# A change to a kernel

A Trainium2 kernel in raw Bass. Each change is traced through the code before it is run; then its result is given, and at the end why.

## The inputs

From the reference program:

~~~python
D_MODEL = 1024
BATCH = 1
SEQ = 512
DEPTH = 2
GRID_W = 64
CTX_LEN = 256
N_MIXERS = 2
N_DN_LAYERS = (DEPTH + N_MIXERS - 1) // N_MIXERS
N_DA_LAYERS = DEPTH // N_MIXERS
DN_HEADS = 8
DN_DK = 128
DN_DV = 128
DN_CONV = 5
DN_CHUNK = 64
DA_HEADS = 8
DA_DIM = 64
DA_QBLOCK = 128
ROPE_BASE = 10000.0
FFN_HIDDEN = -(-(8 * D_MODEL) // (3 * 256)) * 256
DEEPNORM_ALPHA = (2.0 * DEPTH) ** 0.25
DEEPNORM_BETA = (8.0 * DEPTH) ** -0.25
LN_EPS = 1e-5
RMS_EPS = 1e-6
N_MEM = 256
HEAD_DIM = 64
SWA_HEADS = 8
SWA_KV_HEADS = 2
SWA_GROUP = SWA_HEADS // SWA_KV_HEADS
WINDOW = 128
SB_HEADS = 8
SB_BLOCK = 128
HGRN_HEAD_DIM = 128
HGRN_HEADS = D_MODEL // HGRN_HEAD_DIM
HGRN_CHUNK = 32
XA_HEADS = 4
XA_HEAD_DIM = D_MODEL // XA_HEADS
D_FF = 128 * ((8 * D_MODEL // 3 + 127) // 128)
CONV_WIDTH = 3
ROPE_THETA = 10000.0
EPS = 1e-6
N_EVEN = (DEPTH + 1) // 2
N_ODD = DEPTH // 2
SWA_Q_W = SWA_HEADS * HEAD_DIM
SWA_KV_W = SWA_KV_HEADS * HEAD_DIM
SB_W = SB_HEADS * HEAD_DIM
def setup_inputs(seed=0):
    out = dict(first_inputs(seed))
    for name, value in second_inputs(seed + 1).items():
        if name != "x":
            out[name + "_2"] = value
    return out
def setup_inputs(seed=0):
    import zlib
    import numpy as np
    out = dict(_drawn_inputs(seed))
    spreads = {}
    factors = {'ada_b': 3.438,
     'dn_norm_g': 8.0,
     'da_lambda': 8.0,
     'da_subln_g': 8.0,
     'norm_cross_2': 8.0,
     'norm_mem_2': 8.0,
     'swa_q_norm_2': 8.0,
     'swa_k_norm_2': 8.0,
     'swa_sinks_2': 31.64,
     'hgrn_o_norm_2': 6.224,
     'xa_q_norm_2': 8.0,
     'xa_k_norm_2': 8.0,
     'norm_ffn_2': 3.683,
     'ffn_conv_b_2': 3.87}
    for name, (base, spread) in spreads.items():
        noise = np.random.default_rng([zlib.crc32(name.encode()), seed]).standard_normal(out[name].shape)
        drawn = base * np.exp(spread * noise) if base else spread * noise
        out[name] = jnp.asarray(drawn.astype(out[name].dtype))
    for name, factor in factors.items():
        out[name] = (out[name] * factor).astype(out[name].dtype)
    return out
~~~

## The kernel

This version passes the check below. Parts that the changes do not touch are left out, as marked.

~~~python
import math
from contextlib import ExitStack
import numpy as np
import concourse.bass as bass
from concourse import mybir
F32 = mybir.dt.float32
I32 = mybir.dt.int32
U32 = mybir.dt.uint32
F32R = mybir.dt.float32r
ALU = mybir.AluOpType
ACT = mybir.ActivationFunctionType
AX = mybir.AxisListType
MUL, ADD, SUB, MAX, MIN = ALU.mult, ALU.add, ALU.subtract, ALU.max, ALU.min
# ... lines 14 to 23 left out
def constants():
# ... lines 25 to 50 left out
    for l in range(5):
        h = 1 << l
        m = (r // (2 * h) == q // (2 * h)) & (r // h % 2 == 1) & (q // h % 2 == 0)
        up = (r // (2 * h) == q // (2 * h)) & (r // h % 2 == 0) & (q // h % 2 == 1)
# ... lines 55 to 66 left out
SM = CO + C_MAIN
WK = SM + 1280
A_END = WK + 24880
W1 = WK + 4096
class Rehearsal:
    def wait_ge(self, sem, value):
        return self
    def then_inc(self, sem, n):
        return self
# ... lines 76 to 80 left out
class Kernel:
# ... lines 82 to 100 left out
        self.cols = self.small(0, 219)
# ... lines 102 to 106 left out
        self.H5 = self.rpair(0, 8, 512)
# ... lines 108 to 121 left out
    def wview(self, m, n, k, off=0):
        i = m % 2
        return [self.rw[:, i * 4096 + j * RS + off:i * 4096 + j * RS + off + k * n].rearrange(
            "p (k n) -> p k n", n=n) for j in range(2)]
    def at(self, *key):
        if self.rehearsing:
            return self.book.get(key, (None, 0))
        return self.book[key]
    def ps(self, *key):
        return self.pb[self.banks[key]]
class Lane:
    def __init__(self, K, name, e):
        self.K, self.name, self.e = K, name, e
        self.sem = K.sem(f"s_{name}")
        self.n, self.m, self.split, self.seen = 0, 0, 0, {}
    def wait_ge(self, sem, value):
        if value and self.seen.get(id(sem), 0) < value:
            self.seen[id(sem)] = value
            self.e.wait_ge(sem, value)
    def own(self):
        self.wait_ge(self.sem, self.n)
    def sig(self, *keys):
        self.n += 1
        self.note(*keys)
        return self.sem, 1
    def note(self, *keys):
        for key in keys:
            self.K.book[key if isinstance(key, tuple) else (key,)] = (self.sem, self.n)
    def free(self, *key):
        self.K.freed.setdefault(key, {})[self.name] = (self.sem, self.n)
# ... lines 152 to 158 left out
        for dst, src in pairs:
            self.e.dma_start(dst, src, allow_slow_non_contiguous=True).then_inc(sem, 16)
        self.K.book[key] = (sem, 16 * len(pairs))
class TensorLane(Lane):
# ... lines 163 to 165 left out
    def bank(self, *key):
        while self.ptr % 8 in self.held:
            self.ptr += 1
        i = self.ptr % 8
        self.ptr += 1
        if self.holder[i] is not None:
            for sem, value in self.K.freed.get(self.holder[i], {}).values():
                self.wait_ge(sem, value)
        self.held.add(i)
        self.holder[i], self.K.banks[key] = key, i
        return self.K.pb[i]
    def close(self, *key):
        self.held.discard(self.K.banks[key])
    def mm(self, out, l, r, start=True, stop=True):
        return self.e.matmul(out, l, r, start=start, stop=stop)
    def mm3(self, out, l, r, start=True, stop=True):
        self.e.matmul(out, l[0], r[0], start=start, stop=False)
        self.e.matmul(out, l[0], r[1], start=False, stop=False)
        return self.e.matmul(out, l[1], r[0], start=False, stop=stop)
# ... lines 185 to 187 left out
    def tile(self, *pts):
        m = self.m
        self.m += 1
        if self.K.rehearsing:
            self.K.tiles.append(pts)
        self.wait_ge(*self.K.at("lo", m))
        return m
# ... lines 195 to 202 left out
class VectorLane(Lane):
# ... lines 204 to 211 left out
    def stt(self, out, a, s, b, op0, op1):
        self.wait_ge(self.sem, self.n)
        return self.e.scalar_tensor_tensor(out=out, in0=a, scalar=s, in1=b, op0=op0, op1=op1)
# ... lines 215 to 223 left out
    def cp(self, out, a):
        self.wait_ge(self.sem, self.n)
        return self.e.tensor_copy(out, a)
# ... lines 227 to 242 left out
    def tile(self):
        K, m = self.K, self.m
        self.m += 1
        while self.split <= min(m + 1, len(K.tiles) - 1):
            t = self.split
            self.split += 1
            if t in K.raw:
                continue
            raw, (hi, lo) = K.mem(t % 2 * RS, tile_words(K.tiles[t])), K.wview(t, tile_words(K.tiles[t]), 1)
            self.wait_ge(*K.at("hi", t))
            self.tt(lo[:, 0, :], raw, hi[:, 0, :].bitcast(F32), SUB).then_inc(*self.sig(("lo", t)))
# ... lines 254 to 256 left out
    def lo(self, dst, src):
# ... lines 258 to 263 left out
    def cp(self, out, a, **kw):
        self.wait_ge(self.sem, self.n)
        return self.e.activation(out, a, ACT.Copy, **kw)
# ... lines 267 to 269 left out
    def tile(self):
        K, m = self.K, self.m
        self.m += 1
        while self.split <= min(m + 1, len(K.tiles) - 1):
            t = self.split
            self.split += 1
            if t in K.raw:
                continue
            raw, (hi, lo) = K.mem(t % 2 * RS, tile_words(K.tiles[t])), K.wview(t, tile_words(K.tiles[t]), 1)
            self.wait_ge(*K.at("landed", t))
            if t >= 2:
                self.wait_ge(*K.at("used", t - 2))
            self.cp(hi[:, 0, :], raw).then_inc(*self.sig(("hi", t)))
class PoolLane(Lane):
    def cp(self, out, a):
        self.wait_ge(self.sem, self.n)
        return self.e.tensor_copy(out, a)
# ... lines 287 to 292 left out
class SyncLane(Lane):
    def weights(self, first, end):
        K = self.K
        for t, pts in list(enumerate(K.tiles))[first:end]:
            i = t % 2
            if t >= 2:
                self.wait_ge(*K.at("used" if t - 2 in K.raw else "lo", t - 2))
            sem = K.sem(f"w_landed{i}")
            for off, src in pts:
                kn, w = src.shape[0] // 128, src.shape[1]
                dst = K.mem(i * RS + off, kn * w).rearrange("p (k n) -> p k n", n=w)
                self.e.dma_start(dst, src.rearrange("(k p) n -> p k n", p=128),
                                 allow_slow_non_contiguous=True).then_inc(sem, 16)
            K.book["landed", t] = (sem, 16 * sum(len(x) for x in K.tiles[i:t + 1:2]))
def tile_words(pts):
    off, src = pts[-1]
# ... lines 309 to 327 left out
K_C, K_CONV, K_NG, K_SUB, K_MIX, K_CROSS, K_MEM, K_FFN, K_ON, K_LB = (
# ... lines 329 to 337 left out
def act_setup(a, K):
    I = K.I
    a.load(("cond",), [(cond_rows(K)[r * 8:r * 8 + 8, :], vec(x)) for r, x in enumerate((I["c"][0], I["c_ctx"]))])
    rows = [vec(I["c"][0]), vec(I["c_ctx"])] + [vec(I["dn_conv"][0, j]) for j in range(5)]
# ... lines 342 to 347 left out
    for r in rows:
        n, done = r.shape[0], 0
        while done < n:
            half, row = divmod(at_row, 128)
# ... lines 352 to 380 left out
    ps = K.ps("cols")
# ... lines 382 to 394 left out
    for kh in range(2):
# ... lines 396 to 407 left out
        ins = p.mm(b[:, 2 * m:2 * m + 2], ada_row(K)[:, m * 128:(m + 1) * 128], K.mem(CO + 832, 2))
# ... lines 409 to 450 left out
        at = [K.scr[i, pc // 6, r, pc % 2 * 512:pc % 2 * 512 + 512].rearrange("(m n) -> m n", n=128) for r in range(2)]
# ... lines 452 to 461 left out
GROUPS = {6: ((0, 512), (512, 256)), 4: ((0, 256), (256, 256))}
class Turn:
    def __init__(self, tag, nt, scale, shift, tmp, part=8):
        self.tag, self.groups, self.scale, self.shift, self.tmp = tag, GROUPS[nt], scale, shift, tmp
        self.part = part
# ... lines 467 to 479 left out
def pe_turn(p, K, T, g, rows=None, part=0):
# ... lines 481 to 489 left out
def act_turn(a, K, T, g, part=0):
    o, n = T.groups[g]
    for j, k in T.items(g, part):
        x = T.tmp[j % 3][:, 0:n]
        if k % 3 != 2:
            scale, shift = T.columns(g, k)
            a.wait_ge(*K.at(T.tag, j))
            if j >= 3:
                a.wait_ge(*K.at(T.tag + "_lo", j - 3))
            a.act(x, K.ps(T.tag, j)[:, 0:n], ACT.Identity, scale=scale, bias=shift).then_inc(*a.sig())
# ... lines 500 to 502 left out
        a.cp(K.toks(k, o, n)[0], x).then_inc(*a.sig((T.tag + "_hi", j)))
def dve_turn(v, K, T, g, part=0):
    o, n = T.groups[g]
    for j, k in T.items(g, part):
        x = T.tmp[j % 3][:, 0:n]
        if k % 3 == 2:
            scale, shift = T.columns(g, k)
            v.wait_ge(*K.at(T.tag, j))
            v.ts(x, K.ps(T.tag, j)[:, 0:n], scale, shift, MUL, ADD).then_inc(*v.sig((T.tag + "_sc", j)))
            v.free(T.tag, j)
        v.wait_ge(*K.at(T.tag + "_hi", j))
        v.lo(K.toks(k, o, n), x).then_inc(*v.sig((T.tag + "_lo", j)))
def pe_featT(p, K, tag, src, nt, nk=8):
    n = 0
    for k in range(nk):
        for g in range(0, nt, 4):
            w = min(4, nt - g)
            b = p.bank(tag, n)
            for t in range(w):
                ins = p.tr(b[:, t * 128:(t + 1) * 128], src(g + t)[:, k * 128:(k + 1) * 128])
            ins.then_inc(*p.sig((tag, n)))
            p.close(tag, n)
            n += 1
# ... lines 526 to 538 stand in the diff
                        p.wait_ge(*K.at(*ready, k))
                    ins = p.mm3(b[:, 0:n], [x[:, k, f * 128:(f + 1) * 128] for x in w], [x[:, k, o:o + n] for x in hT],
# ... lines 541 to 548 stand in the diff
    for kh in range(2):
        m = p.tile((0, src[kh * 512:(kh + 1) * 512, :]))
        w = K.wview(m, n, 4)
        for b, t in zip(bs, tiles):
            for k in range(4):
                kk = kh * 4 + k
                if ready and t == tiles[0]:
                    p.wait_ge(*K.at(*ready, kk))
                xs = K.toks(kk, t * 128, 128) if hT is None else [x[:, kk, t * 128:(t + 1) * 128] for x in hT]
                ins = p.mm3(b[:, 0:n], xs, [x[:, k, :] for x in w], kk == 0, kk == 7)
            if kh:
                ins.then_inc(*p.sig((tag, t), ("used", m)))
                p.close(tag, t)
            elif t == tiles[-1]:
                ins.then_inc(*p.sig(("used", m)))
# ... lines 564 to 570 stand in the diff
    at = chunk_places(nt)
    return K.rpair(at[c % len(at)], 4, 768 if nt > 4 else 512)
def pe_out(p, K, tag, W, Kn, nt, ready=None, between=(), chunks=False, turn=None):
    between = dict(between)
    for c, (h, k0, kn) in enumerate(out_chunks(Kn)):
        if k0 == 0:
            bs = {}
        m = p.tile((0, W[k0 * 128:(k0 + kn) * 128, h * 512:(h + 1) * 512]))
        w = K.wview(m, 512, kn)
        last = k0 + kn == Kn
        for k, t in ([(k, t) for k in range(kn) for t in range(nt)] if c < 2 and h == 0 else
# ... lines 582 to 584 left out
            elif t == 0 and h == 0:
                if turn:
                    turn(k0 + k)
                if ready:
                    p.wait_ge(*K.at(*ready, k0 + k))
# ... lines 590 to 596 left out
            if last and k == kn - 1:
                ins.then_inc(*p.sig((tag, t, h), ("used", m), (tag + "_used", c)))
                p.close(tag, t, h)
        if not last:
            ins.then_inc(*p.sig(("used", m), (tag + "_used", c)))
        if c in between:
            between[c]()
def act_chunk(a, K, tag, c, Kn, nt, src, ready):
    h, k0, kn = out_chunks(Kn)[c]
# ... lines 606 to 608 left out
    for k in range(kn):
        a.wait_ge(*K.at(*ready, k0 + k))
        a.cp(chunk_parts(K, c, nt)[0][:, k, 0:nt * 128], src[:, k0 + k, 0:nt * 128]).then_inc(
            *a.sig((tag + "_chunk_hi", c, k)))
def dve_chunk(v, K, tag, c, Kn, nt, src):
    h, k0, kn = out_chunks(Kn)[c]
    for k in range(kn):
        v.wait_ge(*K.at(tag + "_chunk_hi", c, k))
        v.lo([x[:, k, 0:nt * 128] for x in chunk_parts(K, c, nt)], src[:, k0 + k, 0:nt * 128]).then_inc(
            *v.sig((tag + "_chunk", c, k)))
def act_out(a, K, tag, Kn, nt, src=None, ready=None, between=(), made=0, begun=0):
# ... lines 620 to 628 left out
def dve_out(v, K, tag, Kn, nt, src=None, gate=None, between=(), after=None, made=0, have=None, begun=0,
            old=None):
    between, end = dict(between), len(out_chunks(Kn))
    for c, (h, k0, kn) in enumerate(out_chunks(Kn)):
# ... lines 633 to 639 left out
        if k0 + kn == Kn:
            for t in range(nt):
# ... lines 642 to 648 left out
                else:
# ... lines 650 to 653 left out
                    v.stt(xs, was, ALPHA, tmp, MUL, ADD).then_inc(*v.sig((tag + "_x", t, h)))
                if after:
                    after(t, h)
def pair_of(K, base, n=1024):
# ... lines 658 to 661 left out
    g.load(key, [(pair_of(K, base)[r], K.scr[i, which, r].partition_broadcast(128)) for r in range(nr)])
# ... lines 663 to 693 left out
def act_ln_root(a, K, tag, t):
    a.root(ln_tmp(K, t)[2], (tag, t))
# ... lines 696 to 702 left out
def dve_ln_after(v, K, tag, T):
    first = group_tiles(T, 0)
# ... lines 705 to 734 left out
def swiglu_order(nt):
    order = [(up, up, f, o, n) for o, n in GROUPS[nt] for up in range(2) for f in range(2)]
    segs = GROUPS[6][:1 + (nt > 4)]
# ... lines 738 to 744 left out
def pe_swiglu(p, K, tag, i, nt, T, rows):
    order, tiles = swiglu_order(nt), {}
    for j, (m, up, f, o, n) in enumerate(order):
# ... lines 748 to 753 left out
        key = (tag, up, f, o)
# ... lines 755 to 759 left out
        ins.then_inc(*p.sig(key, ("used", tiles[m])))
        p.close(*key)
def act_swiglu(a, K, tag, nt, T, ahead=None):
# ... lines 763 to 765 left out
    for j, (m, up, f, o, n) in enumerate(swiglu_order(nt)):
# ... lines 767 to 780 left out
def dve_swiglu(v, K, tag, nt, T, ahead=None):
# ... lines 782 to 784 left out
    for j, (m, up, f, o, n) in enumerate(swiglu_order(nt)):
# ... lines 786 to 832 left out
        ins = p.tr(b[:, t * 32:t * 32 + 32], ab_rows(K)[:, t * 128:(t + 1) * 128])
# ... lines 834 to 838 left out
        a.cp(ab_rows(K)[:, o:o + n], K.ps("ab", s)[0:32, 0:n]).then_inc(*a.sig("ab_rows"))
# ... lines 840 to 852 left out
    a.act(u2, u2, ACT.Exp, scale=-1.0).then_inc(*a.sig("sp_exp"))
# ... lines 854 to 891 left out
    ps = K.ps("dn_G")
# ... lines 893 to 950 left out
        h4, part = PARTS[r]
        h = hg * 4 + h4
        if part in (K_, V_):
# ... lines 954 to 963 left out
def pe_dn_post(p, K, hg, h4, part, sums):
# ... lines 965 to 967 left out
    src = activated(K, h4, part)
    if part in (K_, Q_):
# ... lines 970 to 974 left out
    if part in (K_, V_):
        p.wait_ge(*K.at("dn_sil", hg, r))
        bs = [p.bank("dn_tok", hg, r, s) for s in range(2)]
# ... lines 978 to 984 left out
    ss, lnk, betak, Gk, rows = norm_mem(K)
# ... lines 986 to 1023 left out
        h4, part = PARTS[r]
        h = hg * 4 + h4
        if part in (K_, V_):
# ... lines 1027 to 1081 left out
    ss, lnk, betak, Gk, rows = norm_mem(K)
# ... lines 1083 to 1182 left out
        ins = p.tr(b[:, h * 128:(h + 1) * 128], B3[0][:, h, :])
# ... lines 1184 to 1212 left out
        ins = p.mm(b[block(r), block(h)], X[block(e), h, :], T[block(e), h, :])
# ... lines 1214 to 1220 left out
        ins = p.mm(b[early, block(h, 64)], B3[1][later, h, early], B3[5][later, h, later])
# ... lines 1222 to 1228 left out
        ins = p.mm(b[early, block(h, 64)], T64[early, h, :], X64[early, h, :])
# ... lines 1230 to 1348 left out
    ps = r2(K.ps("TTx", 5, *U)[:, 0:128], 4)
# ... lines 1350 to 1469 left out
    ss, rows = tail_sums(K).rearrange("p (c h) -> p c h", h=4)[:, :, h4], tail_rows(K, h4)
# ... lines 1471 to 1542 left out
    for n, (wk, c0, f, segs) in enumerate(da_tiles()):
# ... lines 1544 to 1569 left out
    for n, (wk, c0, f, segs) in enumerate(da_tiles()):
# ... lines 1571 to 1596 left out
    for n, (wk, c0, f, segs) in enumerate(da_tiles()):
# ... lines 1598 to 1632 left out
    for n, (wk, c0, f, segs) in enumerate(da_tiles()):
# ... lines 1634 to 1691 left out
    a.act(e, da_scores(K, n, c), ACT.Exp, bias=bias[:, c:c + 1], scale=-1.0, accum_out=total[:, c:c + 1]).then_inc(
        *a.sig(("da_e", n, c)))
# ... lines 1694 to 1749 left out
def act_da_tail(a, K):
# ... lines 1751 to 1753 left out
    for h in range(8):
# ... lines 1755 to 1757 left out
        a.cp(K.H5[0][:, h, :], K.ps("daT", h)[:, :], scale=K.tmpc[:, 40:41]).then_inc(*a.sig(("daT_hi", h)))
def dve_da_tail(v, K):
    gain = K.tmpc[:, 40:41]
    def mean(j):
        ss = da_root(K, j)
        v.ts(ss, ss, 1.0 / 128.0, 1e-6, MUL, ADD).then_inc(*v.sig(("ms", "da", j)))
# ... lines 1764 to 1769 left out
    v.ts(gain, K.cols[:, K_SUB:K_SUB + 1], 1.0 - LI, None, MUL).then_inc(*v.sig("da_gain"))
    inverse(0)
    for s in range(10):
# ... lines 1773 to 1779 left out
        if s >= 2:
            hi, lo = (x[:, s - 2, :] for x in K.H5)
            v.wait_ge(*K.at("daT_hi", s - 2))
            v.stt(lo, K.ps("daT", s - 2)[:, :], gain, hi.bitcast(F32), MUL, SUB).then_inc(*v.sig(("daT_lo", s - 2)))
# ... lines 1784 to 1788 left out
def act_flow_root(a, K, tag, t):
    a.root(K.tmpc[:, 56 + t:57 + t], (tag, t))
def dve_flow_mean(v, K, tag, t):
    ss = K.tmpc[:, 48 + 2 * t:50 + 2 * t]
    v.wait_ge(*K.at(tag + "_sq", t))
    v.ts(K.tmpc[:, 56 + t:57 + t], ss[:, 0:1], ss[:, 1:2], 1e-6, ADD, ADD).then_inc(*v.sig(("ms", tag, t)))
def dve_flow_row(v, K, tag, src, t, rows):
    r = K.tmpc[:, 56 + t:57 + t]
    v.wait_ge(*K.at("sd", tag, t))
    v.rcp(r, r).then_inc(*v.sig())
    v.ts(rows[:, t, :], src(t), r, None, MUL).then_inc(*v.sig((tag + "_row", t)))
def act_flow_sums(a, K, otag, tag):
    src = x_row(K)
    def first():
# ... lines 1803 to 1805 left out
    def second():
        for t in range(4):
            a.wait_ge(*K.at(otag + "_x", t, 1))
            act_flow_square(a, K, tag, src, t, 1)
            if t:
# ... lines 1811 to 1817 stand in the diff
            return
        if t >= 1:
# ... lines 1820 to 1847 stand in the diff
    xs = K.X[:, t, :]
    v.wait_ge(*K.at("sd", "ln4", t))
    v.rcp(sd, sd).then_inc(*v.sig())
    v.stt(xs, xs, mv[:, 0:1], gain, SUB, MUL).then_inc(*v.sig())
    v.stt(xs, xs, sd, bias, MUL, ADD).then_inc(*v.sig(("ln4_x", t)))
def dve_last_norm(v, K, base):
    src, rows = x_row(K), tok_rows(W1, K)
    def after(t, h):
        dve_ln_stats(v, K, t, h)
        if h == 0:
            return
# ... lines 1859 to 1891 stand in the diff
    for t in tiles[0::2]:
        a.wait_ge(*K.at(tag, t))
# ... lines 1894 to 1900 left out
SWW = W1 + 12288
# ... lines 1902 to 1915 left out
def ab_out(K):
    return K.mem(W1, 2048).rearrange("p (t n) -> p t n", n=512)
def swapped_k(K):
    return K.mem(SWW + 5696, 512).rearrange("p (t n) -> p t n", n=128)
def pool_ab_loads(g, K):
# ... lines 1921 to 1924 left out
    pairs += [(gr[:, h, :], I["swa_q_norm_2" if h < 8 else "swa_k_norm_2"][0].partition_broadcast(128)) for h in range(10)]
    g.load(("ab",), pairs)
# ... lines 1927 to 1933 stand in the diff
    p.wait_ge(*K.at("ab_ksw"))
# ... lines 1935 to 1940 left out
    def behind(kh, t):
        for i in (kh * 8 + t * 2, kh * 8 + t * 2 + 1):
            pe_sw(p, K, i)
    pe_proj_tok(p, K, "ab_vb", wi[:, 1792:2304], K.H5, t4, None, behind)
# ... lines 1945 to 1947 left out
def act_ab_proj(a, K):
    qk, q5, k5, va, qb5, kb5, vb = ab_mem(K)
    cs, gr, snk, posi, posf, ang, kk, sn, co = ab_small(K)
    def feat(tag, dst, f, by):
# ... lines 1952 to 1959 stand in the diff
        a.cp(dst, src).then_inc(*a.sig("sw_mask"))
    for o, by in ((0, 1.0), (128, 0.0), (256, 0.0), (384, 1.0), (512, 0.0), (640, 0.0), (768, 0.0)):
        a.cp(K.rx[:, 8576 + o:8704 + o], us, scale=by).then_inc(*a.sig("sb_mask"))
# ... lines 1963 to 1968 stand in the diff
    for t in range(4):
        ps = K.ps("ab_k", t)
# ... lines 1971 to 1974 left out
    for f in range(4):
        if f % 2 == 0:
            a.tile()
        a.root(K.tmpc[:, 60:70], ("ab", f))
# ... lines 1979 to 1987 left out
    for kh in range(2):
# ... lines 1989 to 1998 left out
def dve_angles(v, K):
    cs, gr, snk, posi, posf, ang, kk, sn, co = ab_small(K)
    v.wait_ge(*K.at("ab"))
    v.cp(posf, posi).then_inc(*v.sig())
    v.tt(ang, bcl(posf, 32), bcm(cs[:, 384:416], 4), MUL).then_inc(*v.sig())
    MG = 12582912.0
    c1 = 6.28125
    c2 = float(np.float32(np.round((2 * math.pi - c1) * 2 ** 21) / 2 ** 21))
    c3 = float(2 * math.pi - c1 - c2)
    for i, (dst, ph) in enumerate(((sn, 0.0), (co, math.pi / 2))):
        v.ts(kk, ang, 1 / (2 * math.pi), ph / (2 * math.pi), MUL, ADD).then_inc(*v.sig())
        v.ts(kk, kk, MG, None, ADD).then_inc(*v.sig())
        v.ts(kk, kk, -MG, None, ADD).then_inc(*v.sig())
        v.stt(dst, kk, -c1, ang, MUL, ADD).then_inc(*v.sig())
        v.stt(dst, kk, -c2, dst, MUL, ADD).then_inc(*v.sig())
        v.stt(dst, kk, -c3, dst, MUL, ADD).then_inc(*v.sig())
        if ph:
            v.ts(dst, dst, ph, None, ADD).then_inc(*v.sig())
        v.ts(dst, dst, 3.1415925, -3.1415925, ALU.min, MAX).then_inc(*v.sig(("ab_ang", i)))
def dve_rotate(v, K, t):
# ... lines 2019 to 2037 left out
    v.tt(x1, x1, t2, SUB).then_inc(*v.sig())
# ... lines 2039 to 2047 stand in the diff
    v.tile()
# ... lines 2049 to 2078 left out
def pe_sw(p, K, i):
    qk, q5, k5, va, qb5, kb5, vb = ab_mem(K)
    one, mask = sw_mask(K)
    if sw_unit(i):
# ... lines 2083 to 2089 left out
        for u in range(2):
            h = hp + 2 * u
            half = h % 2
# ... lines 2093 to 2215 left out
        ins = p.mm(b[pr, kb * 128:512], vb[:, kb, h * 64:h * 64 + 64], a[:, SB_COL[kb]:SB_COL[kb] + n], kb == 0, kb == 3)
# ... lines 2217 to 2278 left out
        ins = p.tr(b[:, t * 128:(t + 1) * 128], ab_out(K)[:, t, k * 128:(k + 1) * 128])
# ... lines 2280 to 2306 left out
    rows = mem_tok(K)[1]
# ... lines 2308 to 2326 left out
    raw, rows = mem_tok(K)
# ... lines 2328 to 2343 left out
def dve_mem_lo(v, K, l):
    for k in range(8):
        hi, lo = (x[:, k, :] for x in K.mT)
# ... lines 2347 to 2350 left out
def pe_cross(p, K, l, otag, W, ready, turn=None):
# ... lines 2352 to 2410 left out
def act_xo_hi(a, K, l, hp):
    for k in range(4 * hp, 4 * hp + 4):
        a.wait_ge(*K.at("xo", l, k))
        a.cp(K.H5[0][:, k, :], K.ps("xo", l, k)[:, :]).then_inc(*a.sig(("xo_hi", l, k)))
def dve_xo_lo(v, K, l, hp):
    for k in range(4 * hp, 4 * hp + 4):
        v.wait_ge(*K.at("xo_hi", l, k))
        v.lo([x[:, k, :] for x in K.H5], K.ps("xo", l, k)[:, :]).then_inc(*v.sig(("xo_lo", l, k)))
# ... lines 2419 to 2425 left out
def dve_head_scale(v, x, t, h, ss, gain, key):
    xs = x[:, t, h * 256:(h + 1) * 256]
    v.stt(xs, xs, ss, gain, MUL, MUL).then_inc(*v.sig(("head",) + key))
# ... lines 2429 to 2458 left out
def act_cross(a, K, l, otag):
    kT, v_, kt, qt, qT = cross_mem(K)
    first, second = act_flow_sums(a, K, otag, f"xq{l}")
    def behind():
        first()
        act_mem_hi(a, K, l)
    act_out(a, K, otag, 8, 4, between={0: lambda: act_mem_norm(a, K, l), 1: behind, 3: second}, begun=l)
# ... lines 2466 to 2490 left out
    first, second = act_flow_sums(a, K, f"x_out{l}", f"nf{l}")
    act_out(a, K, f"x_out{l}", 8, 4, between={0: lambda: act_xo_hi(a, K, l, 1), 1: first, 3: second})
def dve_cross(v, K, l, otag):
    kT, v_, kt, qt, qT = cross_mem(K)
    gq = head_gains(K)[:, 0:256]
    def keys():
# ... lines 2497 to 2503 stand in the diff
            dve_mem_lo(v, K, l)
    dve_out(v, K, otag, 8, 4, between={0: keys}, after=after, begun=l)
# ... lines 2506 to 2622 left out
def cf_tiles():
    return [(f2 * 4 + part * 2 + f, part, f2 * 2 + f) for f2 in range(11) for part in range(2) for f in range(2)]
def pool_cf_loads(g, K, l):
    g.wait_ge(*K.at("xu_o", l, 7))
    rows = [vec(K.I["ffn_conv_w_2"][l, j]) for j in range(3)] + [vec(K.I["ffn_conv_b_2"][l])]
    g.load(("conv", l), [(cf_stage(K)[j][0:44, :], rows[j]) for j in range(4)])
def pe_conv_cols(p, K, l):
# ... lines 2630 to 2632 left out
        ins = p.tr(b[:, j * 44:(j + 1) * 44], cf_stage(K)[j][0:44, :])
    ins.then_inc(*p.sig(("conv_T", l)))
# ... lines 2635 to 2657 stand in the diff
        a.wait_ge(*K.at("cf", l, n))
        if n >= 4:
            a.wait_ge(*K.at("cf_conv", l, n - 4))
        a.cp(cf_raw(K, n)[:, 2:514], K.ps("cf", l, n)[:, :]).then_inc(*a.sig(("cf_raw", l, n)))
        a.free("cf", l, n)
# ... lines 2663 to 2670 left out
    for j in range(4):
        v.zero(cf_raw(K, j)[:, 0:2]).then_inc(*v.sig(("cf_edge", l)))
# ... lines 2673 to 2679 stand in the diff
        raw, acc, ci = cf_raw(K, n), cf_acc(K, n), part * 22 + ft
        v.wait_ge(*K.at("cf_raw", l, n))
# ... lines 2682 to 2684 left out
        v.stt(acc, raw[:, 1:513], cw[:, 44 + ci:45 + ci], acc, MUL, ADD).then_inc(*v.sig())
        v.stt(acc, raw[:, 0:512], cw[:, ci:ci + 1], acc, MUL, ADD).then_inc(*v.sig(("cf_conv", l, n)))
def pool_conv_ffn(g, K, l):
    for n, part, ft in cf_tiles():
        if part:
            g.wait_ge(*K.at("cf_silu", l, n - 2))
            g.wait_ge(*K.at("cf_conv", l, n))
            g.tt(cf_out(K)[:, ft, :], cf_acc(K, n - 2), cf_acc(K, n), MUL).then_inc(*g.sig(("cf_GT", l, ft)))
HGW = W1 + 16384
def hg_mem(K):
    qT, kT, lf = (K.mem(W1 + o, 4096).rearrange("p (k n) -> p k n", n=512) for o in (0, 4096, 8192))
    return qT, kT, lf, K.mem(W1 + 12288, 4096).rearrange("p (t n) -> p t n", n=1024)
def lb_cols(K):
    return [K.tmpc[:, 8 * j:8 * j + 8] for j in range(5)]
def hg_gate_buf(K, n):
# ... lines 2700 to 2706 stand in the diff
    pe_proj_feat(p, K, "hg", wi[:, 3072:4096], K.H5, [(0, 512)])
def act_hg_proj(a, K):
    qT, kT, lf, vt = hg_mem(K)
    mx, e0, e1, den, oml = lb_cols(K)
    a.wait_ge(*K.at("lb_e"))
    a.act(e0, e0, ACT.Exp).then_inc(*a.sig())
# ... lines 2713 to 2719 stand in the diff
    for h in range(8):
        if h % 2 == 0:
# ... lines 2722 to 2724 left out
        a.act(kT[:, h, :], K.ps("hf", h, 0)[:, :], ACT.Sigmoid, scale=-1.0).then_inc(*a.sig(("h_sigk", h)))
# ... lines 2726 to 2741 left out
def dve_hg_proj(v, K):
# ... lines 2743 to 2746 left out
    v.tt(e0, b0, mx, SUB).then_inc(*v.sig())
    v.tt(e1, b1, mx, SUB).then_inc(*v.sig("lb_e"))
# ... lines 2749 to 2752 left out
    v.tt(e1, e1, den, MUL).then_inc(*v.sig())
    v.tt(e1, e0, e1, ADD).then_inc(*v.sig())
# ... lines 2755 to 2761 stand in the diff
    for h in range(8):
        if h % 2 == 0:
# ... lines 2764 to 2811 left out
        ins = p.tr(b[:, c * 128:(c + 1) * 128], lf[:, h, c * 128:(c + 1) * 128])
# ... lines 2813 to 2955 left out
    ps, masks = K.ps("h_x", i), hg_masks(K)
# ... lines 2957 to 3037 left out
def act_hg_tail(a, K):
    act_hg_square(a, K, 0)
    for s in range(10):
# ... lines 3041 to 3046 left out
        if s >= 2:
            h = s - 2
            a.wait_ge(*K.at("hgt_g", h))
            a.cp(K.H5[0][:, h, :], hg_out_gate(K, h)).then_inc(*a.sig(("hgt_hi", h)))
def dve_hg_tail(v, K):
    for s in range(11):
        if s < 8:
            ss = hg_squares(K, s)
            v.wait_ge(*K.at("hgt_ss", s))
            v.ts(ss, ss, 1.0 / 128.0, 1e-6, MUL, ADD).then_inc(*v.sig(("ms", "hgt", s)))
# ... lines 3057 to 3063 left out
        if 2 <= s < 10:
# ... lines 3065 to 3067 left out
            v.stt(hg_out_gate(K, h), K.ps("hgt", h)[:, :], K.cols[:, K_ON:K_ON + 1], hg_out_gate(K, h), MUL, MUL).then_inc(
                *v.sig(("hgt_g", h)))
            v.free("hgt", h)
        if s >= 3:
            h = s - 3
            v.wait_ge(*K.at("hgt_hi", h))
            v.lo([x[:, h, :] for x in K.H5], hg_out_gate(K, h)).then_inc(*v.sig(("hgt_lo", h)))
# ... lines 3075 to 3078 left out
ADA_FIRST = (0, 2, 1, 3)
# ... lines 3080 to 3082 left out
def pe_program(p, K):
    t1, t2, t3, t4 = turns(K)
    pe_setup(p, K)
    first = [pe_ada(p, K, 0, pc) for pc in ADA_FIRST]
    next(first[0])
    pe_columns(p, K)
    for part in range(2):
# ... lines 3090 to 3116 left out
    pe_turn(p, K, t4, 0, "ln3_row")
    pe_swiglu(p, K, "g1", 1, 4, t4, "ln3_row")
# ... lines 3119 to 3141 stand in the diff
    t1, t2, t3, t4 = turns(K)
    act_setup(a, K)
    for part in range(2):
# ... lines 3145 to 3183 left out
    act_ln_rows(a, K, "ln3", t4, 0)
    yield "ln3"
    a.wait_ge(*K.at("m4_cols"))
    act_turn(a, K, t4, 0)
    act_ln_rows(a, K, "ln3", t4, 1)
    out, ready = swiglu_out(K, 4), ("g1_GT",)
    act_swiglu(a, K, "g1", 4, t4, lambda: act_chunk(a, K, "down1", 0, 22, 4, out, ready))
    a.wait_ge(*K.at("g1", *swiglu_last(4)))
    act_out(a, K, "down1", 22, 4, out, ready, made=1)
# ... lines 3193 to 3209 stand in the diff
    a.meet("hg")
# ... lines 3211 to 3217 stand in the diff
    t1, t2, t3, t4 = turns(K)
    dve_setup(v, K)
    for part in range(2):
# ... lines 3221 to 3260 left out
    dve_out(v, K, "da_out", 8, 4, gate=pair_of(K, WK + 6144), after=dve_ln_after(v, K, "ln3", t4), have="res2",
            begun=1, old=da_rows(K))
    yield "ln3"
    dve_turn(v, K, t4, 0)
    dve_ln_second(v, K, "ln3", t4)
    out = swiglu_out(K, 4)
    dve_swiglu(v, K, "g1", 4, t4, lambda: dve_chunk(v, K, "down1", 0, 22, 4, out))
    v.wait_ge(*K.at("gate_rows", 1, 1))
# ... lines 3269 to 3284 stand in the diff
    v.meet("hg")
# ... lines 3286 to 3292 stand in the diff
    pipeline([pool_ada(g, K, 0, pc) for pc in ADA_FIRST], 2, 1)
    side = (step for i, pc in SIDE for step in pool_ada(g, K, i, pc))
# ... lines 3295 to 3375 left out
def program(nc, I, consts, out, stop=None):
    with ExitStack() as ctx:
        K = Kernel(nc, ctx, I, consts, out)
# ... lines 3379 to 3381 left out
        K.rehearsing = False
        with nc.Block() as block:
            @block.sync
            def _(e):
                sp_program(SyncLane(K, "sp", e), K)
            @block.tensor
            def _(e):
                run_to(pe_program(TensorLane(K, e), K), stop)
            @block.vector
            def _(e):
                run_to(dve_program(VectorLane(K, "dve", e), K), stop)
            @block.scalar
            def _(e):
                run_to(act_program(ScalarLane(K, "act", e), K), stop)
            @block.gpsimd
            def _(e):
# ... lines 3398 to 3421 left out
~~~

## The check

Each version is built for the chip and then run in the instruction-level simulator with its race detector on. The run must end, and the outputs must be finite and agree with the reference within bounds. A version can fail by a data race, a semaphore race, a deadlock, NaN or inf, wrong values, a read of memory that it has not written, or a refusal by the build. The simulator fills memory that was never written with NaN and refuses most reads of bytes that still belong to an earlier tile.

## Change 1, to the kernel above

~~~diff
--- before.py
+++ after.py
@@ -526,13 +526,13 @@
 def feat_order(nt, nk=8):
     return [(n, k, g * 128, min(4, nt - g) * 128)
             for n, (k, g) in enumerate((k, g) for k in range(nk) for g in range(0, nt, 4))]
-def pe_proj_feat(p, K, tag, src, hT, segs, ready=None, behind=None):
+def pe_proj_feat(p, K, tag, src, hT, segs, ready=None, first=0):
     for c0 in range(0, src.shape[1], 256):
         m = p.tile((0, src[:, c0:c0 + 256]))
         w = K.wview(m, 256, 8)
         for f in range(2):
             for s, (o, n) in enumerate(segs):
-                key = (tag, c0 // 128 + f, s)
+                key = (tag, first + c0 // 128 + f, s)
                 b = p.bank(*key)
                 for k in range(8):
                     if ready and c0 + f + s == 0:
@@ -541,8 +541,6 @@
                                 k == 0, k == 7)
                 ins.then_inc(*p.sig(key, ("used", m)))
                 p.close(*key)
-            if behind:
-                behind(c0 // 128 + f)
 def pe_proj_tok(p, K, tag, src, hT, tiles, ready=None, behind=None):
     n = src.shape[1]
     bs = [p.bank(tag, t) for t in tiles]
@@ -564,7 +562,8 @@
             if behind:
                 behind(kh, t)
 def out_chunks(Kn):
-    return [(h, k0, min(4, Kn - k0)) for h in range(2) for k0 in range(0, Kn, 4)]
+    cut = [0] + list(range(Kn % 4 or 4, Kn + 1, 4))
+    return [(0, k0, min(4, Kn - k0)) for k0 in range(0, Kn, 4)] + [(1, i, j - i) for i, j in zip(cut, cut[1:])]
 def chunk_places(nt):
     return (0, 6144) if nt > 4 else (8192, 0, 4096)
 def chunk_parts(K, c, nt):
@@ -1811,7 +1810,7 @@
                 act_flow_root(a, K, tag, t - 1)
         act_flow_root(a, K, tag, 3)
     return first, second
-def dve_flow_after(v, K, tag, rows):
+def dve_flow_after(v, K, tag, rows, whole=False):
     src = x_row(K)
     def after(t, h):
         if h == 0:
@@ -1820,28 +1819,89 @@
             dve_flow_mean(v, K, tag, t - 1)
         if t >= 2:
             dve_flow_row(v, K, tag, src, t - 2, rows)
-        if t == 3:
+        if t == 3 and whole:
             dve_flow_mean(v, K, tag, 3)
             dve_flow_row(v, K, tag, src, 2, rows)
             dve_flow_row(v, K, tag, src, 3, rows)
     return after
+def half(tag, g):
+    return f"{tag}_{'ab'[g]}"
+def act_flow_halves(a, K, tag, kcol):
+    act_flow_hi(a, K, tag, kcol, 0)
+    a.tile()
+    act_flow_hi(a, K, tag, kcol, 1)
+def dve_flow_halves(v, K, tag, kcol, rows):
+    src = x_row(K)
+    dve_flow_mean(v, K, tag, 3)
+    dve_flow_row(v, K, tag, src, 2, rows)
+    dve_flow_lo(v, K, tag, kcol, 0)
+    dve_flow_row(v, K, tag, src, 3, rows)
+    v.tile()
+    dve_flow_lo(v, K, tag, kcol, 1)
+def pe_feat_halves(p, K, flow, rows, srcs, keys):
+    ms, bs = [], []
+    for g in range(2):
+        pe_flow_T(p, K, flow, rows, g)
+        c = slice(g * 256, g * 256 + 256)
+        for n in range(4):
+            if g == 0:
+                bs.append(p.bank(*keys[n]))
+                if n % 2 == 0:
+                    ms.append(p.tile((0, srcs[n // 2])))
+            w, f = K.wview(ms[n // 2], 256, 8), n % 2
+            for k in range(8):
+                if n == 0:
+                    p.wait_ge(*K.at(half(flow, g) + "_lo", k))
+                ins = p.mm3(bs[n][:, c], [x[:, k, f * 128:(f + 1) * 128] for x in w], [x[:, k, c] for x in K.H5],
+                            k == 0, k == 7)
+            if g:
+                ins.then_inc(*p.sig(keys[n], ("used", ms[n // 2])))
+                p.close(*keys[n])
+def pe_tok_halves(p, K, flow, rows, tag, src):
+    ms, bs = [], []
+    for g in range(2):
+        pe_flow_T(p, K, flow, rows, g)
+        for kh in range(2):
+            for t in (2 * g, 2 * g + 1):
+                if kh == 0:
+                    bs.append(p.bank(tag, t))
+                if g == 0 and t == 0:
+                    ms.append(p.tile((0, src[kh * 512:(kh + 1) * 512, :])))
+                w = K.wview(ms[kh], 512, 4)
+                for k in range(4):
+                    if t == 2 * g:
+                        p.wait_ge(*K.at(half(flow, g) + "_lo", kh * 4 + k))
+                    ins = p.mm3(bs[t][:, :], [x[:, kh * 4 + k, t * 128:(t + 1) * 128] for x in K.H5],
+                                [x[:, k, :] for x in w], kh + k == 0, kh * 4 + k == 7)
+                if kh:
+                    ins.then_inc(*p.sig((tag, t), ("used", ms[1])))
+            if g and kh == 0:
+                ins.then_inc(*p.sig(("used", ms[0])))
+    for t in range(4):
+        p.close(tag, t)
 def tok_rows(o, K, nt=4):
     return K.mem(o, 1024 * nt).rearrange("p (t n) -> p t n", n=1024)
-def pe_flow_T(p, K, tag, rows):
-    for t in range(4):
+def flow_part(tag, g):
+    return (tag, 0, 512) if g is None else (half(tag, g), g * 256, 256)
+def pe_flow_T(p, K, tag, rows, g=None):
+    name, o, n = flow_part(tag, g)
+    for t in range(o // 128, (o + n) // 128):
         p.wait_ge(*K.at(tag + "_row", t))
-    pe_featT(p, K, tag, lambda t: rows[:, t, :], 4)
-def act_flow_hi(a, K, tag, kcol):
+    pe_featT(p, K, name, lambda t: rows[:, o // 128 + t, :], n // 128)
+def act_flow_hi(a, K, tag, kcol, g=None):
+    name, o, n = flow_part(tag, g)
     for k in range(8):
-        a.wait_ge(*K.at(tag, k))
-        a.cp(K.H5[0][:, k, :], K.ps(tag, k)[:, :], scale=K.cols[:, kcol + k:kcol + k + 1]).then_inc(*a.sig((tag + "_hi", k)))
-def dve_flow_lo(v, K, tag, kcol):
+        a.wait_ge(*K.at(name, k))
+        a.cp(K.H5[0][:, k, o:o + n], K.ps(name, k)[:, 0:n], scale=K.cols[:, kcol + k:kcol + k + 1]).then_inc(
+            *a.sig((name + "_hi", k)))
+def dve_flow_lo(v, K, tag, kcol, g=None):
+    name, o, n = flow_part(tag, g)
     for k in range(8):
-        hi, lo = (x[:, k, :] for x in K.H5)
-        v.wait_ge(*K.at(tag + "_hi", k))
-        v.stt(lo, K.ps(tag, k)[:, :], K.cols[:, kcol + k:kcol + k + 1], hi.bitcast(F32), MUL, SUB).then_inc(
-            *v.sig((tag + "_lo", k)))
-        v.free(tag, k)
+        hi, lo = (x[:, k, o:o + n] for x in K.H5)
+        v.wait_ge(*K.at(name + "_hi", k))
+        v.stt(lo, K.ps(name, k)[:, 0:n], K.cols[:, kcol + k:kcol + k + 1], hi.bitcast(F32), MUL, SUB).then_inc(
+            *v.sig((name + "_lo", k)))
+        v.free(name, k)
 def dve_last_affine(v, K, t, base):
     st, mv, sd, nb = ln_tmp(K, t)
     gain, bias = pair_of(K, base)
@@ -1859,33 +1919,46 @@
         dve_ln_mean(v, K, "ln4", t)
         if t == 0:
             v.wait_ge(*K.at("ln_rows", 4))
-        else:
+        elif t < 3:
             dve_last_affine(v, K, t - 1, base)
-        if t >= 2:
-            dve_flow_mean(v, K, "nab", t - 2)
+        if t == 2:
+            dve_flow_mean(v, K, "nab", 0)
         if t == 3:
+            dve_flow_mean(v, K, "nab", 1)
             dve_flow_row(v, K, "nab", src, 0, rows)
-            dve_last_affine(v, K, 3, base)
-            dve_flow_mean(v, K, "nab", 2)
+            dve_last_affine(v, K, 2, base)
             dve_flow_row(v, K, "nab", src, 1, rows)
-            dve_flow_mean(v, K, "nab", 3)
-            dve_flow_row(v, K, "nab", src, 2, rows)
-            dve_flow_row(v, K, "nab", src, 3, rows)
     return after
+def dve_last_halves(v, K, base):
+    src, rows = x_row(K), tok_rows(W1, K)
+    dve_last_affine(v, K, 3, base)
+    dve_flow_lo(v, K, "nab", K_MIX, 0)
+    v.tile()
+    for t in (2, 3):
+        dve_flow_mean(v, K, "nab", t)
+    for t in (2, 3):
+        dve_flow_row(v, K, "nab", src, t, rows)
+    dve_flow_lo(v, K, "nab", K_MIX, 1)
 def act_last_square(a, K, t):
     a.wait_ge(*K.at("ln4_x", t))
     for h in range(2):
         act_flow_square(a, K, "nab", x_row(K), t, h)
 def act_last_norm(a, K):
-    for t in range(4):
+    for t in range(3):
         act_ln_root(a, K, "ln4", t)
         if t:
             act_last_square(a, K, t - 1)
-        if t >= 2:
-            act_flow_root(a, K, "nab", t - 2)
+    act_flow_root(a, K, "nab", 0)
+    act_ln_root(a, K, "ln4", 3)
+    act_flow_root(a, K, "nab", 1)
+    act_last_square(a, K, 2)
+def act_last_halves(a, K):
+    act_flow_hi(a, K, "nab", K_MIX, 0)
+    a.tile()
     act_last_square(a, K, 3)
     act_flow_root(a, K, "nab", 2)
     act_flow_root(a, K, "nab", 3)
+    act_flow_hi(a, K, "nab", K_MIX, 1)
 def x_row(K):
     return lambda t: K.X[:, t, :]
 def act_tok_out(a, K, tag, tiles, dst):
@@ -1927,7 +2000,7 @@
 def pe_ab_proj(p, K):
     qk, q5, k5, va, qb5, kb5, vb = ab_mem(K)
     wi, t4 = K.I["ab_w_in_2"][0], range(4)
-    pe_proj_tok(p, K, "ab_q", wi[:, 0:512], K.H5, t4, ("nab_lo",))
+    pe_tok_halves(p, K, "nab", tok_rows(W1, K), "ab_q", wi[:, 0:512])
     pe_proj_tok(p, K, "ab_k", wi[:, 512:768], K.H5, t4)
     pe_proj_feat(p, K, "ab_qb", wi[:, 768:1280], K.H5, [(0, 512)])
     pe_proj_feat(p, K, "ab_kb", wi[:, 1280:1792], K.H5, [(0, 512)])
@@ -1952,8 +2025,6 @@
         a.wait_ge(*K.at(tag, f, 0))
         a.cp(dst[:, f, :], K.ps(tag, f, 0)[:, :], scale=by).then_inc(*a.sig((tag, "out")))
         a.free(tag, f, 0)
-    a.tile()
-    a.tile()
     a.wait_ge(*K.at("ab"))
     us = cs[:, 256:384]
     for dst, src in zip(sw_mask(K), (K.ident, cs[:, 0:256])):
@@ -1963,6 +2034,7 @@
     for i, dst in enumerate((sn, co)):
         a.wait_ge(*K.at("ab_ang", i))
         a.act(dst, dst, ACT.Sin).then_inc(*a.sig("ab_sin"))
+    a.tile()
     act_tok_out(a, K, "ab_q", range(4), lambda t: qk[:, t, 0:512])
     a.tile()
     a.tile()
@@ -2039,9 +2111,8 @@
     v.tt(x2, x2, t3, ADD).then_inc(*v.sig())
 def dve_ab_proj(v, K):
     qk, q5, k5, va, qb5, kb5, vb = ab_mem(K)
+    dve_angles(v, K)
     v.tile()
-    v.tile()
-    dve_angles(v, K)
     v.ts(sinks(K), ab_small(K)[2], -1.0, None, MUL).then_inc(*v.sig())
     dve_tok_out(v, K, "ab_q", range(4), lambda t: qk[:, t, 0:512])
     v.tile()
@@ -2497,7 +2568,7 @@
         v.wait_ge(*K.at("xgain", l))
         v.ts(gq, gq, -1.0 / 16.0, None, MUL).then_inc(*v.sig())
         dve_mem_norm(v, K, l)
-    flow = dve_flow_after(v, K, f"xq{l}", tok_rows(W1 + 10240, K))
+    flow = dve_flow_after(v, K, f"xq{l}", tok_rows(W1 + 10240, K), True)
     def after(t, h):
         flow(t, h)
         if (t, h) == (3, 0):
@@ -2635,23 +2706,25 @@
     p.close("conv", l)
 def pe_conv_ffn(p, K, l):
     up = K.I["ffn_w_up_2"][l]
-    for n, part, ft in cf_tiles():
+    def weights(n, part, ft):
+        c0 = part * 2816 + ft * 128
+        return up[:, c0:c0 + 256]
+    order = cf_tiles()
+    pe_feat_halves(p, K, f"nf{l}", tok_rows(W1, K), [weights(*order[n]) for n in (0, 2)], [("cf", l, n) for n in range(4)])
+    for n, part, ft in order[4:]:
         if n % 2 == 0:
-            c0 = part * 2816 + ft * 128
-            m = p.tile((0, up[:, c0:c0 + 256]))
+            m = p.tile((0, weights(n, part, ft)))
         w = K.wview(m, 256, 8)
         f = n % 2
         b = p.bank("cf", l, n)
         for k in range(8):
-            if n == 0:
-                p.wait_ge(*K.at(f"nf{l}_lo", k))
             ins = p.mm3(b[:, :], [x[:, k, f * 128:(f + 1) * 128] for x in w], [x[:, k, :] for x in K.H5], k == 0, k == 7)
         ins.then_inc(*p.sig(("cf", l, n), ("used", m)))
         p.close("cf", l, n)
 def act_conv_ffn(a, K, l):
     a.wait_ge(*K.at("cf_edge", l))
     for n, part, ft in cf_tiles():
-        if n % 2 == 0:
+        if n and n % 2 == 0:
             a.tile()
         if n == 40:
             act_chunk(a, K, f"cf_out{l}", 0, 22, 4, cf_out(K), ("cf_GT", l))
@@ -2673,7 +2746,7 @@
 def dve_conv_ffn(v, K, l):
     cw = K.mem(CF + 512, 176)
     for n, part, ft in cf_tiles():
-        if n % 2 == 0:
+        if n and n % 2 == 0:
             v.tile()
         if n == 40:
             dve_chunk(v, K, f"cf_out{l}", 0, 22, 4, cf_out(K))
@@ -2700,7 +2773,8 @@
     return K.mem(HGW + n % 4 * 512, 512)
 def pe_hg_proj(p, K):
     wi = K.I["hgrn_w_in_2"][0]
-    pe_proj_feat(p, K, "hq", wi[:, 0:1024], K.H5, [(0, 512)], ("nhg_lo",))
+    pe_feat_halves(p, K, "nhg", tok_rows(W1, K), [wi[:, 0:256], wi[:, 256:512]], [("hq", f, 0) for f in range(4)])
+    pe_proj_feat(p, K, "hq", wi[:, 512:1024], K.H5, [(0, 512)], first=4)
     pe_proj_feat(p, K, "hf", wi[:, 1024:2048], K.H5, [(0, 512)])
     for j in range(2):
         pe_proj_tok(p, K, f"hv{j}", wi[:, 2048 + j * 512:2560 + j * 512], K.H5, range(4))
@@ -2713,7 +2787,8 @@
     a.act(e1, e1, ACT.Exp).then_inc(*a.sig("lb_exp"))
     for f in range(0, 8):
         if f % 2 == 0:
-            a.tile()
+            if f:
+                a.tile()
             a.wait_ge(*K.at("hq", f, 0))
             a.cp(qT[:, f, :], K.ps("hq", f, 0)[:, :]).then_inc(*a.sig())
             a.free("hq", f, 0)
@@ -2755,7 +2830,8 @@
     v.tt(e1, e1, e0, SUB).then_inc(*v.sig())
     v.ts(oml, e1, -1.0, 1.0, MUL, ADD).then_inc(*v.sig())
     for f in range(1, 8, 2):
-        v.tile()
+        if f > 1:
+            v.tile()
         v.wait_ge(*K.at("hq", f, 0))
         v.cp(qT[:, f, :], K.ps("hq", f, 0)[:, :]).then_inc(*v.sig())
         v.free("hq", f, 0)
@@ -3119,23 +3195,19 @@
     pe_out(p, K, "down1", K.I["ffn_w_down"][1], 22, 4, chunks=True)
     p.wait_ge(*K.at("consts2"))
     yield "b1"
-    pe_flow_T(p, K, "nab", tok_rows(W1, K))
     pe_ab_proj(p, K)
     pe_sb(p, K)
     pe_cross(p, K, 0, "ab_out", K.I["ab_w_out_2"][0], ("abT_lo",))
     yield "x0"
-    pe_flow_T(p, K, "nf0", tok_rows(W1, K))
     pe_conv_ffn(p, K, 0)
     pe_out(p, K, "cf_out0", K.I["ffn_w_down_2"][0], 22, 4, chunks=True)
     yield "f0"
-    pe_flow_T(p, K, "nhg", tok_rows(W1, K))
     pe_hg_proj(p, K)
     p.meet("hg_proj")
     pe_hg_units(p, K)
     p.meet("hg")
     pe_cross(p, K, 1, "hg_out", K.I["hgrn_w_out_2"][0], ("hgt_lo",), pe_hg_ahead(p, K))
     yield "x1"
-    pe_flow_T(p, K, "nf1", tok_rows(W1, K))
     pe_conv_ffn(p, K, 1)
     pe_out(p, K, "cf_out1", K.I["ffn_w_down_2"][1], 22, 4, chunks=True)
 def act_program(a, K):
@@ -3193,17 +3265,17 @@
     act_last_norm(a, K)
     a.wait_ge(*K.at("consts2"))
     yield "b1"
-    act_flow_hi(a, K, "nab", K_MIX)
+    act_last_halves(a, K)
     act_ab_proj(a, K)
     act_sb(a, K)
     act_cross(a, K, 0, "ab_out")
     yield "x0"
-    act_flow_hi(a, K, "nf0", K_FFN)
+    act_flow_halves(a, K, "nf0", K_FFN)
     act_conv_ffn(a, K, 0)
     first, second = act_flow_sums(a, K, "cf_out0", "nhg")
     act_out(a, K, "cf_out0", 22, 4, cf_out(K), ("cf_GT", 0), {5: first, 11: second}, 1)
     yield "f0"
-    act_flow_hi(a, K, "nhg", K_MIX + 8)
+    act_flow_halves(a, K, "nhg", K_MIX + 8)
     act_hg_proj(a, K)
     a.meet("hg_proj")
     act_hg_units(a, K)
@@ -3211,7 +3283,7 @@
     act_hg_tail(a, K)
     act_cross(a, K, 1, "hg_out")
     yield "x1"
-    act_flow_hi(a, K, "nf1", K_FFN + 8)
+    act_flow_halves(a, K, "nf1", K_FFN + 8)
     act_conv_ffn(a, K, 1)
     act_out(a, K, "cf_out1", 22, 4, cf_out(K), ("cf_GT", 1), made=1)
 def dve_program(v, K):
@@ -3269,16 +3341,16 @@
     dve_out(v, K, "down1", 22, 4, out, pair_of(K, WK + 17408), after=dve_last_norm(v, K, WK + 20480), made=1, have="res3")
     v.wait_ge(*K.at("consts2"))
     yield "b1"
-    dve_flow_lo(v, K, "nab", K_MIX)
+    dve_last_halves(v, K, WK + 20480)
     dve_ab_proj(v, K)
     dve_sb(v, K)
     dve_cross(v, K, 0, "ab_out")
     yield "x0"
-    dve_flow_lo(v, K, "nf0", K_FFN)
+    dve_flow_halves(v, K, "nf0", K_FFN, tok_rows(W1, K))
     dve_conv_ffn(v, K, 0)
     dve_out(v, K, "cf_out0", 22, 4, cf_out(K), after=dve_flow_after(v, K, "nhg", tok_rows(W1, K)), made=1)
     yield "f0"
-    dve_flow_lo(v, K, "nhg", K_MIX + 8)
+    dve_flow_halves(v, K, "nhg", K_MIX + 8, tok_rows(W1, K))
     dve_hg_proj(v, K)
     v.meet("hg_proj")
     dve_hg_units(v, K)
@@ -3286,7 +3358,7 @@
     dve_hg_tail(v, K)
     dve_cross(v, K, 1, "hg_out")
     yield "x1"
-    dve_flow_lo(v, K, "nf1", K_FFN + 8)
+    dve_flow_halves(v, K, "nf1", K_FFN + 8, tok_rows(W1, K))
     dve_conv_ffn(v, K, 1)
     dve_out(v, K, "cf_out1", 22, 4, cf_out(K), made=1)
 def pool_program(g, K):
~~~

### Trace

1. The hunks in order.
- `pe_proj_feat`: `behind` goes, and `first` shifts the key index.
- `out_chunks`: the h=1 half is cut with the short chunk first. This touches rx chunk places, weight tiles and the `_used`/`_chunk` keys.
- `dve_flow_after`: the t=3 tail runs only with `whole`.
- New `half`, `act_flow_halves`, `dve_flow_halves`, `pe_feat_halves`, `pe_tok_halves`: H5 columns 0:256 and 256:512, names `nab_a`/`nab_b` and the like, two weight tiles held across both halves, and 4 PSUM banks.
- `pe_flow_T`, `act_flow_hi`, `dve_flow_lo` take `g`.
- The ln4 code: affine 3, square 3 and rows 2 and 3 move behind `b1`.
- ab, conv and hg projections: `tile()` calls move and `dve_angles` moves.
- `xq` passes True. The programs call the halves.

2. `out_chunks(22)`: `cut = [0] + range(2, 23, 4)` = 0,2,6,10,14,18,22. The h=1 list is (0,2),(2,4),(6,4),(10,4),(14,4),(18,4). That makes 6 + 6 = 12 chunks, as before, so the keys {5, 11} in `between` still name the last chunk of each h. Coverage is 22 rows without overlap. `out_chunks(8)`: cut = 0,4,8, unchanged. `last = k0 + kn == Kn` holds at c=5 and c=11. `k0 == 0` holds at c=0 and c=6, so `bs = {}` is right. The weight tile is at most 4*512 = 2048 words. Chunk 0, made ahead, is still (0,0,4).

3. Does the larger chunk 11 meet H5? Its place is `at[11 % 3]` = 4096, which overlaps the H5 pair. The first H5 write, `act_flow_hi(..., 0)`, waits `K.at(name, k)`, a transpose issued after the last `pe_out` matmul. The Trainium skill's TensorE page states that matmuls complete in program order, so that wait covers the chunk reads. Closed.

4. PSUM bits in `pe_feat_halves`: for bank bs[n], g=0 writes columns 0:256 with start at k=0 and stop at k=7, then g=1 starts on 256:512. The second start clears bits over the whole bank. Is a partial sum lost? The Trainium skill's PSUM page says only bits are cleared, not data, and the first group is already complete. Nothing accumulates on 0:256 afterwards. The data stays.

5. `pe_tok_halves`: start is `kh + k == 0`, true only at kh=0, k=0. For kh=1, k=0 the sum is 1, so it accumulates. Each t has its own bank: bs grows 0,1 in g=0 and 2,3 in g=1, so bs[t] matches. ms gets tile T at (g0,kh0,t0) and T+1 at (g0,kh1,t0). `used` for T is signalled at g=1, kh=0, after t=3. `used` for T+1 takes its last value at g=1, t=3, and the book keeps that. Readers of `(ab_q, 0)` may start while PE writes other banks, and `close` comes at the end. No shared bank.

6. Tile counts and a possible cycle for nab. With T the first ab_q tile, earlier calls have split up to T. PE g=0 kh=1 needs `lo` T+1. ACT: `act_flow_hi` 0, then `a.tile()` splits T+1, which needs `used` T-1 (down1, finished). DVE: `flow_lo` 0, then `v.tile()` makes lo T+1. Neither needs g=1. The next `a.tile()` stands after the Sin calls; it splits T+2 and waits `used` T, which needs PE g=1 and hence `nab_b_lo`, already queued ahead on both engines. ACT has 1+1 calls where it had 2, and DVE 1+1 where it had 2. No cycle.

7. The ln4 chain. DVE after(2): mean ln4 2, affine 1, mean nab 0 (waits `nab_sq` 0). After(3): mean ln4 3, mean nab 1, row 0, affine 2, row 1. ACT: root 0; root 1, square 0; root 2, square 1; root nab 0; ln root 3; root nab 1; square 2. Square 1 needs `ln4_x` 1, from after(2). DVE's mean nab 1 needs only square 1. Row 1 needs root nab 1, which needs ln root 3, whose mean is already issued. Square 2 needs affine 2, and affine 2 needs ln root 2. Every wait points backwards.

8. Tail: DVE does affine 3, lo a, tile, means 2 and 3, rows 2 and 3, lo b. ACT does hi a, tile, square 3, roots 2 and 3, hi b. Mean 3 needs square 3, which needs `ln4_x` 3, first in the DVE list. PE's `nab_b` transposes wait rows 2 and 3. It closes, apart from one question: affine 3 now follows `v.wait_ge(*K.at("consts2"))`. Should Pool issue consts2 behind something waiting on `ln4_x` 3 or `nab_row` 3, that would hang. Pool's lines are left out, and nothing printed shows it.

9. The gain pair at WK+20480 = W1+16384 is now read later by affine 3. `swapped_k` at SWW+5696 = W1+17984 lies in that range, but it belongs to k processing, after ab_k. The wait of `pool_ab_loads` is left out. Any wait on an `ln4_x` 3 or row 3 key still covers it.

10. Conv: `order[0]` = (0,0,0) gives c0 = 0 and `order[2]` = (2,1,0) gives c0 = 2816, the former tiles. Keys ("cf", l, 0..3) match `K.ps("cf", l, n)`. ACT and DVE skip tile at n=0 and take one in the halves: 22 in all. At n=2, `a.tile()` splits T+2 and waits `used` T, signalled at g=1, n=1. PE gets there because hi b and lo b precede it.

11. Flow tail for nf and nhg: after(3) leaves mean 2 and row 1 done, and the halves add mean 3, row 2, lo a, row 3, tile, lo b. ACT's `act_flow_root(a, K, tag, 3)` needs mean 3, which is first in the halves. `nf_a` transposes need rows 0 and 1 only. No circle. `xq` keeps the whole tail by True.

12. Banks: g=1 transposes run with 4 banks held (2 for tok), leaving 4. `nf_b` 4 takes the bank of `nf_b` 0, freed by `v.free(name, k)` after the DVE lo, which itself waits for the ACT hi. Neither engine waits for PE g=1 matmuls in that stretch. It progresses.

13. Rows at W1 under qT: qT[:,0] is written after `("hq", 0, 0)`, signalled only in g=1 after all `nhg_b` transposes. For qk, ACT and DVE arrive after hi b and lo b, hence after all `nab_b` transposes. H5 columns written in half b are disjoint from those PE reads in g=0. hg tiles: ACT 1+3, DVE 1+3, PE 2+2; keys hq 0..3, then `first=4` gives 4..7.

14. ab order: the mask writes to rx 8576 and up need chunk 9 of down1 dead. Hi b waits on transposes issued after it, so it is. `dve_angles` waits "ab" and feeds Sin before the ACT tile; PE's ab_q needs neither.

15. Forecast: no fault appears in the printed lines. The riskiest new access is PE's half-b write into a bank whose half a is complete. It is closed by the cf/hq key being signalled only under `if g:`, with a start that clears bits and not data. The residual risk is the left-out Pool waits around consts2 and "ab".

Verdict before the run: it passes the check (chance of passing: 82 in 100).

### Result

The version passed the check.

## Why change 1 passed

A near version deadlocked:

~~~text
DeadlockException: Deadlock detected!
simulate(): machine quiescent with 40 timeline(s) still parked — deadlock:
  core 0 I-15211: parked on SemWait { wait: SyncWait { sync_type: semaphore, id: 101, ant_name: Some("s_act"), wait_mode: sem_ge_imm, wait_value: Some(1261), wait_reg: None }, receive_overhead_ns: 29 }
  core 0 I-15229
~~~

From that version to this one:

~~~diff
--- before.py
+++ after.py
@@ -1876,7 +1876,8 @@
                 if kh:
                     ins.then_inc(*p.sig((tag, t), ("used", ms[1])))
-                    p.close(tag, t)
             if g and kh == 0:
                 ins.then_inc(*p.sig(("used", ms[0])))
+    for t in range(4):
+        p.close(tag, t)
 def tok_rows(o, K, nt=4):
     return K.mem(o, 1024 * nt).rearrange("p (t n) -> p t n", n=1024)
~~~

The place most easily broken is PSUM bank reuse inside `pe_tok_halves`. `bank` takes the banks in turn, skips those in `held`, and waits for the recorded `free` of the previous holder.

Count banks from the one that `nab_a` 0 takes. `nab_a` 0..7 take 0..7, `ab_q` 0 and 1 take 0 and 1, and `nab_b` 0..5 take 2..7. With `ab_q` 0 and 1 still held, `nab_b` 6 and 7 skip to banks 2 and 3. These are the banks of `nab_b` 0 and 1, freed by `v.free(name, k)` without help from later PE work.

The near version ran `p.close(tag, t)` inside g=0, so `nab_b` 6 got the bank of `ab_q` 0. PE then waits for the `ab_q` readers' free. ACT reaches `act_tok_out(a, K, "ab_q", ...)` only after `act_flow_hi(a, K, "nab", K_MIX, 1)`, which waits for `nab_b` 6. That is a cycle.

The message shows a wait for `s_act` to reach 1261. Likely this is PE's wait for that free, or a wait stuck behind it; the message names neither engine nor key, and the reader bodies are left out. The closing loop at the end of `pe_tok_halves` keeps the banks held. The deciding rule comes from the code.

On a chip. No chip run of this version is shown, and a pass in the simulator leaves that open.

The trace in hindsight. The forecast was right. Step 12 decided it: it counted two banks held for the token case and saw that the g=1 transposes recycle banks of their own half, whose frees wait for no later PE matmul. It walked the ring only for `nf_b`. Step 5 noted that "`close` comes at the end" without saying what that placement prevents, and step 15 ranked the accumulate bits as the riskiest place instead. Steps 8, 9 and 15 left doubts on Pool lines that are not printed; the pass settles for the simulator that `consts2` makes no cycle and that no race on the gain rows was reported.

To carry over. When a PSUM tile is filled in two passes with other bank requests between them, walk the bank ring through those requests and check that no bank goes to them while its reader stands behind them in its own queue.
